# A change to a kernel

A Trainium2 kernel in raw Bass. Each change is traced through the code before it is run; then its result is given, and at the end why.

## The inputs

From the reference program:

~~~python
D_MODEL = 1024
BATCH = 1
SEQ = 256
DEPTH = 2
N_MIXERS = 2
N_ATTN_LAYERS = (DEPTH + 1) // 2
N_SGU_LAYERS = DEPTH // 2
N_HEADS = 16
N_KV_HEADS = 4
HEAD_DIM = 64
Q_PER_KV = N_HEADS // N_KV_HEADS
WINDOW = 128
BLOCK = 128
Q_DIM = N_HEADS * HEAD_DIM
KV_DIM = N_KV_HEADS * HEAD_DIM
QKV_DIM = Q_DIM + 2 * KV_DIM
ALIBI_MAX_BIAS = 8.0
CHUNK = 128
SGU_HALF = 3 * D_MODEL
N_SGU_GROUPS = 8
SGU_GROUP_DIM = SGU_HALF // N_SGU_GROUPS
D_FF = 2816
CONV_WIDTH = 3
EPS = 1e-6
DEPTH_2 = 1
D_SSM = D_MODEL
SSM_HEAD_DIM = 64
SSM_HEADS = D_SSM // SSM_HEAD_DIM
SSM_GROUPS = 2
SSM_STATE = 128
CONV_WIDTH_2 = 5
D_XBC = D_SSM + 2 * SSM_GROUPS * SSM_STATE
ATTN_HEAD_DIM = 64
ATTN_HEADS = D_MODEL // ATTN_HEAD_DIM
ATTN_KV_HEADS = 4
D_ATTN = ATTN_HEADS * ATTN_HEAD_DIM
D_KV = ATTN_KV_HEADS * ATTN_HEAD_DIM
D_MIX = D_SSM + D_ATTN
D_FF_2 = 4 * D_MODEL
IN_SIZES = (D_SSM, D_XBC, 2 * SSM_HEADS, D_ATTN, D_KV, D_KV)
D_IN = sum(IN_SIZES)
_drawn_inputs = setup_inputs
def setup_inputs(seed=0):
    out = dict(first_inputs(seed))
    for name, value in second_inputs(seed + 1).items():
        if name != "x":
            out[name + "_2"] = value
    return out
def setup_inputs(seed=0):
    import zlib
    import numpy as np
    out = dict(_drawn_inputs(seed))
    spreads = {}
    factors = {'sgu_ln_g': 3.365,
     'sgu_ln_b': 8.0,
     'ffn_conv_b': 3.192,
     'conv_b_2': 8.0,
     'd_skip_2': 5.5,
     'ssm_norm_2': 2.898,
     'attn_sink_2': 8.0,
     'norm_mlp_post_2': 3.059}
    for name, (base, spread) in spreads.items():
        noise = np.random.default_rng([zlib.crc32(name.encode()), seed]).standard_normal(out[name].shape)
        drawn = base * np.exp(spread * noise) if base else spread * noise
        out[name] = __import__('jax').numpy.asarray(drawn.astype(out[name].dtype))
    for name, factor in factors.items():
        out[name] = (out[name] * factor).astype(out[name].dtype)
    return out
~~~

## The kernel

This version passes the check below. Parts that the changes do not touch are left out, as marked.

~~~python
import math
from collections import namedtuple
import concourse.bass as bass
import numpy as np
from concourse import mybir
F32 = mybir.dt.float32
F32R = mybir.dt.float32r
ACT = mybir.ActivationFunctionType
ALU = mybir.AluOpType
AX = mybir.AxisListType
P = 128
SEQ = 256
TT = SEQ // P
D = 1024
KT = D // P
EPS = 1e-6
HEADS, KV_HEADS, DH = 16, 4, 64
REP = HEADS // KV_HEADS
# ... lines 19 to 24 left out
FT = 2816 // P
# ... lines 26 to 31 left out
RING = 6
WARM_FIRST, WARM = 2, 4
HELD = 4
UNIT = 1024
# ... lines 36 to 38 left out
N_SGV = N_FFN0 + 3 * FT
# ... lines 40 to 42 left out
N_MIX = N_FFN1 + 3 * FT
# ... lines 44 to 64 left out
def build(nc, w, x_in, cols_in, misc_in, tables_in, rows_in, ws_in, wdt_in, out):
# ... lines 66 to 72 left out
    w_hi = sb("w_hi", [P, RING, UNIT], F32R)
    w_lo = sb("w_lo", [P, RING, UNIT], F32R)
    x = sb("x", [P, TT, D])
    both = sb("both", [P, 2, 2 * KT, SEQ], F32R)
    a_hi, a_lo = both[:, 0], both[:, 1]
# ... lines 78 to 82 left out
    wdt_hi = sb("wdt_hi", [P, KT, 32], F32R)
    wdt_lo = sb("wdt_lo", [P, KT, 32], F32R)
# ... lines 85 to 87 left out
    ps = nc.alloc_psum_tensor("ps", [P, 8, 512], F32)
# ... lines 89 to 100 left out
    raw_loaded = [sem(f"raw_loaded{s}") for s in range(RING)]
    hi_done = sem("hi_done")
    lo_done = sem("lo_done")
    unit_used = sem("unit_used")
# ... lines 105 to 110 left out
    def hi_of(act, n, i=0):
        s = n % RING
        act.wait_ge(raw_loaded[s], 16 * (n // RING + 1) + 16 * i)
        if n >= RING:
            act.wait_ge(unit_used, n - RING + 1 + RING * i)
        act.activation(w_hi[:, s, :], raw[:, s, :], ACT.Copy).then_inc(hi_done, 1)
    def lo_of(dve, n, i=0):
        s = n % RING
        dve.wait_ge(hi_done, n + 1 + RING * i)
        dve.tensor_tensor(w_lo[:, s, :], raw[:, s, :], w_hi[:, s, :].bitcast(F32),
                          ALU.subtract).then_inc(lo_done, 1)
    act_at, dve_at = [0], [0]
    def hi_to(act, n):
        while act_at[0] <= min(n, UNITS - 1):
            hi_of(act, act_at[0])
            act_at[0] += 1
    def lo_to(dve, n):
        while dve_at[0] <= min(n, UNITS - 1):
            lo_of(dve, dve_at[0])
            dve_at[0] += 1
    def three(pe, o, l_hi, l_lo, r_hi, r_lo, first, last):
        pe.matmul(o, l_hi, r_hi, start=first, stop=False)
        pe.matmul(o, l_hi, r_lo, start=False, stop=False)
        return pe.matmul(o, l_lo, r_hi, start=False, stop=last)
    def features(pe, n, o, i=0, pre=None):
        s = n % RING
        pe.wait_ge(lo_done, n + 1 + RING * i)
        for k in range(KT):
            if pre is not None:
                pe.wait_ge(pre.lo, pre.base + k + 1)
            c = slice(k * P, (k + 1) * P)
            mm = three(pe, o, w_hi[:, s, c], w_lo[:, s, c], a_hi[:, k, :], a_lo[:, k, :],
                       k == 0, k == KT - 1)
        mm.then_inc(unit_used, 1)
    def features_apart(pe, n, bank, i=0, pre=None):
        s = n % RING
        pe.wait_ge(lo_done, n + 1 + RING * i)
        for k in range(KT):
            if pre is not None:
                pe.wait_ge(pre.lo, pre.base + k + 1)
            for low in ((False, True), (True, False))[k % 2]:
                if low:
                    mm = pe.matmul(ps[:, bank, 0:SEQ], w_lo[:, s, tile(k)], a_hi[:, k, :], start=False, stop=False)
                else:
# ... lines 155 to 179 stand in the diff
        for k in range(nk):
            if pre is not None:
                pe.wait_ge(pre.lo, pre.base + k0 + k + 1)
            c = slice(k * width, (k + 1) * width)
            for tt in tiles:
                t = slice(tt * P, (tt + 1) * P)
                mm = three(pe, o[tt], a_hi[:, k0 + k, t], a_lo[:, k0 + k, t],
                           w_hi[:, s, c], w_lo[:, s, c], k0 + k == 0, k0 + k == KT - 1)
        if tiles[-1] == TT - 1:
            mm.then_inc(unit_used, 1)
    def accumulate(pe, n, slot, first, last, i=0, tiles=range(TT), cs=range(2)):
        s = n % RING
        if tiles[0] == 0 and cs[0] == 0:
            pe.wait_ge(lo_done, n + 1 + RING * i)
        for tt in tiles:
# ... lines 195 to 200 left out
        if tiles[-1] == TT - 1 and cs[-1] == 1:
            mm.then_inc(unit_used, 1)
        return mm
    pre_sems = signals("pre", "sum mean root inv scaled turned hi lo")
    post_sems = signals("post", "part base term sum root inv added")
    next_sems = signals("next", "sum root inv turned hi lo row row_out")
    Norm = namedtuple("Norm", "n sum mean root inv scaled turned hi lo")
    Pre = namedtuple("Pre", "lo base")
# ... lines 209 to 211 left out
    def turn_pe(pe, q, base=4, tiles=range(KT)):
# ... lines 213 to 219 left out
    def keep_warm(pe, products, bank, *after):
        pe.wait_ge(*after)
# ... lines 222 to 224 left out
        for tt in range(TT):
# ... lines 226 to 253 left out
    def turned(k, base=4):
# ... lines 255 to 257 left out
    def halves_act(act, q, g, base=4, tiles=range(KT), slot=0):
        for k in tiles:
            act.wait_ge(q.turned, KT // 2 * q.n + k // 2 + 1)
            act.activation(a_hi[:, slot + k, :], turned(k, base), ACT.Copy, scale=gain(g, k)).then_inc(q.hi, 1)
    def halves_dve(dve, q, g, base=4, tiles=range(KT), slot=0):
        for k in tiles:
            dve.wait_ge(q.hi, KT * q.n + k // 2 * 2 + 2)
            dve.scalar_tensor_tensor(a_lo[:, slot + k, :], turned(k, base), gain(g, k),
                                     a_hi[:, slot + k, :].bitcast(F32), ALU.mult,
                                     ALU.subtract).then_inc(q.lo, 1)
    def update(n, n_last, power):
        return Update(n, n_last, power, *post_sems, next_sems)
# ... lines 270 to 275 left out
    def factors_dve(dve, u):
        n = sum(v.power > 0 for v in updates[:u.n])
        dve.wait_ge(u.next.inv, TT * u.n)
        r, f = st[:, 14:14 + TT], st[:, FACTOR:FACTOR + TT]
        if u.power == 2:
            dve.tensor_tensor(f, r, r, ALU.mult).then_inc(factor_ready, 1)
        else:
            dve.tensor_copy(f, r).then_inc(factor_ready, 1)
        dve.wait_ge(factor_ready, 2 * n + 1)
        dve.scalar_tensor_tensor(st[:, FACTOR_SQ:FACTOR_SQ + TT], f, 1.0 / D, f, ALU.mult,
                                 ALU.mult).then_inc(factor_ready, 1)
    def factors_there(eng, u):
        if u.power:
            eng.wait_ge(factor_ready, 2 * sum(v.power > 0 for v in updates[:u.n + 1]))
    acc = [ps[:, 2 * tt:2 * tt + 2, :].rearrange("p a b -> p (a b)") for tt in range(TT)]
    def acc_ready(eng, u, tt, h):
        if tt and h:
            eng.wait_ge(unit_used, u.n_last + 1)
        else:
            eng.wait_ge(u.part, 2 * u.n + tt + 1)
    def after(u):
        return Pre(u.next.lo, 2 * KT * u.n + KT)
    def tile(tt):
        return slice(tt * P, (tt + 1) * P)
    def held_pe(pe, u, held, ready, turn_early):
        for tt, cs in ((0, (0, 1)), (1, (0,)), (1, (1,))):
            for n, slot in held:
                if tt == 0:
                    ready(slot)
                mm = accumulate(pe, n, slot, False, n == u.n_last, tiles=(tt,), cs=cs)
                if turn_early and tt and cs[0] and n == held[1][0]:
                    turn_tile_pe(pe, u, 0)
            if not (tt and cs[0]):
                mm.then_inc(u.part, 1)
    def spun(u, tt, k):
        right = (6, 7, 2, 3) if u.n in (0, 2) else (6, 7, 1, 2)
        bank, c = right[k // 2] if tt else 4 + k // 4, k % 2 if tt else k % 4
# ... lines 313 to 320 stand in the diff
    def row_pe(pe, u, bank):
        for tt in range(TT):
            pe.wait_ge(u.next.inv, TT * u.n + tt + 1)
            mm = pe.matmul(ps[:, bank, tile(tt)], st[:, 14 + tt:15 + tt].to_broadcast([P, P]), ident,
                           start=True, stop=True)
        mm.then_inc(u.next.row, 1)
    def row_dve(dve, rows, bank):
        dve.wait_ge(next_sems.row, rows)
        dve.tensor_copy(ROW, ps[:, bank, 0:SEQ]).then_inc(next_sems.row_out, 1)
        dve.wait_ge(next_sems.row_out, rows)
    def square_act(act, u, tt, h=None):
# ... lines 332 to 335 left out
    def root_act(act, u, tt):
        if tt:
            act.wait_ge(u.base, u.n + 1)
# ... lines 339 to 343 left out
    def next_act(act, u, tt):
        act.wait_ge(u.added, 4 * u.n + 2 * tt + 2)
        act.activation(junk[:, :], x[:, tt, :], ACT.Square,
                       accum_out=st[:, 8 + tt:9 + tt]).then_inc(u.next.sum, 1)
        act.wait_ge(u.next.sum, TT * u.n + tt + 1)
        act.activation(st[:, 12 + tt:13 + tt], st[:, 8 + tt:9 + tt], ACT.Sqrt, bias=EPS_COL,
                       scale=1.0 / D).then_inc(u.next.root, 1)
    def hi_tile_act(act, u, tt, g, tiles=range(KT)):
        for k in tiles:
            act.wait_ge(u.next.turned, KT * (TT * u.n + tt) + spun_with(tt, k))
            act.activation(a_hi[:, k, tile(tt)], spun(u, tt, k), ACT.Copy,
                           scale=gain(g, k)).then_inc(u.next.hi, 1)
    def lo_tile_dve(dve, u, tt, g):
        for k in range(KT):
            dve.wait_ge(u.next.hi, KT * (TT * u.n + tt) + spun_with(tt, k))
            dve.scalar_tensor_tensor(a_lo[:, k, tile(tt)], spun(u, tt, k), gain(g, k),
                                     a_hi[:, k, tile(tt)].bitcast(F32), ALU.mult,
                                     ALU.subtract).then_inc(u.next.lo, 1)
    def term_dve(dve, u, tt, h, r):
# ... lines 363 to 365 left out
        if tt and h == 0:
            dve.tensor_scalar(st[:, 24:25], st[:, 22:23], mean_scale(u, tt), EPS, ALU.mult,
                              ALU.add).then_inc(u.base, 1)
# ... lines 369 to 384 left out
    def half(h):
        return slice(h * D // 2, (h + 1) * D // 2)
# ... lines 387 to 417 stand in the diff
        term_dve(dve, u, 1, 0, r)
# ... lines 419 to 431 stand in the diff
            row_dve(dve, rows, 2)
        lo_to(dve, u.n_last + ahead)
    def last_update_act(act, u):
        act.preload_act_table(ACT.Sqrt)
# ... lines 436 to 441 left out
        for tt in range(TT):
# ... lines 443 to 447 left out
    def ffn_sems(name):
        return signals(name, "gate_part gate_summed copied conv gelu part summed product hi lo")
    def f_g(n0, t):
        return n0 + (2 * t if t < 2 else 3 * t - 2 if t < FT - 1 else 3 * t - 3)
    def f_out(n0, t):
        return n0 + (3 * t + 6 if t < FT - 4 else 2 * FT + t)
    def f_slot(t):
        return KT + (t % 2 if t < FT - 2 else t - FT + 4)
    def ffn_in_pe(pe, f, n0, t, i=0):
        if t >= 3:
            pe.wait_ge(f.summed, t - 1 + 2 * i)
        g_bank, u_bank = f_banks(t, i)
# ... lines 460 to 471 stand in the diff
        accumulate(pe, f_out(n0, 0), f_slot(0), True, False)
        ffn_in_pe(pe, f, n0, 3)
        pe.wait_ge(f.lo, 2)
        accumulate(pe, f_out(n0, 1), f_slot(1), False, False)
        with pe.Fori(0, (FT - 6) // 2) as i:
            for t in (4, 5):
                ffn_in_pe(pe, f, n0, t, i)
                pe.wait_ge(f.lo, t - 1 + 2 * i)
                accumulate(pe, f_out(n0, t - 2), f_slot(t), False, False, i)
        ffn_in_pe(pe, f, n0, FT - 2)
        ffn_in_pe(pe, f, n0, FT - 1)
        held = [(f_out(n0, t), f_slot(t)) for t in range(FT - HELD, FT)]
        held_pe(pe, following, held, lambda slot: pe.wait_ge(f.lo, FT - HELD + [s for _, s in held].index(slot) + 1), turn_early)
    def ffn_act_step(act, f, n0, t, i, split):
        b = t % 2
        act.wait_ge(unit_used, f_g(n0, t) + 1 + RING * i)
        if t >= 2:
            act.wait_ge(f.gate_summed, t - 1 + 2 * i)
        act.activation(F_GP[:, b, :], ps[:, f_banks(t, i)[0], SEQ:2 * SEQ], ACT.Copy).then_inc(f.gate_part, 1)
        split(0)
        act.wait_ge(f.conv, 3 * t + 3 + 6 * i)
        if t >= 2:
            act.wait_ge(f.product, t - 1 + 2 * i)
        act.activation(F_GL[:, b, :], F_CV[:, b, :], ACT.Gelu_apprx_tanh).then_inc(f.gelu, 1)
        act.wait_ge(unit_used, f_g(n0, t) + 2 + RING * i)
        if t >= 2:
            act.wait_ge(f.summed, t - 1 + 2 * i)
        act.activation(F_UP[:, b, :], ps[:, f_banks(t, i)[1], SEQ:2 * SEQ], ACT.Copy).then_inc(f.part, 1)
        split(1)
        act.wait_ge(f.product, t + 1 + 2 * i)
        if 2 <= t < FT - 2:
            act.wait_ge(unit_used, f_out(n0, t - 2) + 1 + RING * i)
        act.activation(a_hi[:, f_slot(t), :], F_PR[:, b, :], ACT.Copy).then_inc(f.hi, 1)
        split(2)
    def ffn_dve_step(dve, f, n0, layer, t, i, split):
# ... lines 507 to 529 left out
        dve.tensor_tensor(F_PR[:, b, :], F_GL[:, b, :], F_US[:, b, :], ALU.mult).then_inc(f.product, 1)
        split(1)
        dve.wait_ge(f.hi, t + 1 + 2 * i)
        dve.tensor_tensor(a_lo[:, f_slot(t), :], F_PR[:, b, :], a_hi[:, f_slot(t), :].bitcast(F32),
                          ALU.subtract).then_inc(f.lo, 1)
        split(2)
    def ffn_run(eng, step, half_of, half_to, at, n0):
        half_to(eng, n0 + 5)
        for t in range(2):
            step(t, 0, lambda j, t=t: half_to(eng, n0 + 6 + 2 * t + min(j, 1)))
        for t in range(2, 4):
            step(t, 0, lambda j, t=t: half_to(eng, f_g(n0, t) + 6 + j))
        with eng.Fori(0, (FT - 6) // 2) as i:
            for t in (4, 5):
                step(t, i, lambda j, t=t: half_of(eng, f_g(n0, t) + 6 + j, i))
        at[0] = f_g(n0, FT - 3) + 9
# ... lines 546 to 551 stand in the diff
    A_Q, A_K, A_V = cut(3072, QT, SEQ), cut(5120, KVT, SEQ), cut(5632, TT, KV_HEADS * DH)
    def qk_bank(j):
        return 4 + j % 4 if j else 0
    def qk1_pe(pe, j, pre=None):
        if j >= 4:
            pe.wait_ge(at1.qk, j - 3)
        features(pe, N_QKV1 + j, ps[:, qk_bank(j), 0:SEQ], pre=pre)
# ... lines 559 to 561 left out
    def qk1_dve(dve, j):
        dve.wait_ge(unit_used, N_QKV1 + j + 1)
# ... lines 564 to 568 left out
    def v1_dve(dve):
        dve.wait_ge(unit_used, N_QKV1 + QKT + 2)
        for tt in range(TT):
# ... lines 572 to 576 left out
        at, off = [], 0
# ... lines 578 to 586 left out
    def attn_pe(pe, q, first):
        seen, at, width = attn_plan(first)
        def scores(g, r):
            if g >= 1:
                pe.wait_ge(q.biased, REP * (g - 1) + r + 2)
            for b in range(TT):
                keys = seen[b]
                for half in range(2):
                    rows = slice(DH * half, DH * half + DH)
# ... lines 596 to 610 left out
        def values(h):
            g, r = h // REP, h % REP
            pe.wait_ge(q.copied, h + 2)
            if g >= 2 and r == 0:
                pe.wait_ge(q.lo, g - 1)
# ... lines 616 to 627 left out
    def attn_act(act, q, first):
        seen, at, width = attn_plan(first)
        def exponentials(g, heads=range(REP)):
            if heads[0] == 0:
# ... lines 632 to 634 left out
                act.activation(stq[:, g % 2, 3, :], stq[:, g % 2, 2, :], ACT.Exp).then_inc(q.exp, 1)
# ... lines 636 to 641 left out
        def copy(h):
# ... lines 643 to 645 left out
            act.activation(A_PT[:, h % 4, 0:width], ps[:, 4 + h % 2, 0:width],
                           ACT.Copy).then_inc(q.copied, 1)
        def high(g):
            act.wait_ge(q.out, REP * (g + 1))
            t = (KT if first else 0) + 2 * g
            act.activation(a_hi[:, t:t + 2, :].rearrange("p a b -> p (a b)"), ps[:, 6 + g % 2, :],
                           ACT.Copy).then_inc(q.hi, 1)
        return AttnAct(exponentials, copy, high)
    def attn_normalise(eng, q, first, g, b, done):
        seen, at, width = attn_plan(first)
        s = A_S[:, g % 3, :, at[b]:at[b] + P * len(seen[b])]
        inv = stq[:, g % 2, 6, b * REP:(b + 1) * REP].rearrange("p (r a) -> p r a", a=1)
        eng.wait_ge(q.den, 2 * g + 2)
        eng.tensor_tensor(s, s, inv.to_broadcast([P, REP, P * len(seen[b])]), ALU.mult).then_inc(done, 1)
    def attn_dve(dve, q, first, m_sink):
        seen, at, width = attn_plan(first)
# ... lines 662 to 674 left out
        def stats(g):
# ... lines 676 to 680 left out
            both = sink.rearrange("p (a r) -> p a r", a=1).to_broadcast([P, TT, REP])
            two = lambda k: stat(k).rearrange("p (b r) -> p b r", b=TT)
            dve.tensor_tensor(two(0), two(0), both, ALU.max).then_inc(q.stat, 1)
            dve.wait_ge(q.stat, 3 * g + 1)
            dve.tensor_scalar(stat(1), stat(0), -1.0, None, ALU.mult).then_inc(q.stat, 1)
            dve.tensor_tensor(two(2), both, two(0), ALU.subtract).then_inc(q.stat, 1)
# ... lines 687 to 699 left out
        def low(g):
            dve.wait_ge(q.hi, g + 1)
            t = (KT if first else 0) + 2 * g
            dve.tensor_tensor(a_lo[:, t:t + 2, :].rearrange("p a b -> p (a b)"), ps[:, 6 + g % 2, :],
                              a_hi[:, t:t + 2, :].rearrange("p a b -> p (a b)").bitcast(F32),
                              ALU.subtract).then_inc(q.lo, 1)
        return AttnDve(biased, stats, maxima, divide, low)
    def wo1(pe, k):
        pe.wait_ge(at1.lo, k // 2 + 1)
# ... lines 709 to 711 left out
    def bias1_act(act):
        act.activation(B_ONE, ident, ACT.Copy).then_inc(bias_hi, 1)
        act.wait_ge(row_loaded[0], 16)
        act.activation(B_HI, row[:, 0, :], ACT.Copy).then_inc(bias_hi, 1)
# ... lines 716 to 724 left out
    def attn1_pe(pe):
        at = attn_pe(pe, at1, True)
# ... lines 727 to 779 left out
        held_pe(pe, updates[0], [(N_WO1 + k, KT + k) for k in range(KT - HELD, KT)],
                lambda slot: pe.wait_ge(at1.lo, (slot - KT) // 2 + 1), True)
    def attn1_act(act):
        at = attn_act(act, at1, True)
# ... lines 784 to 819 left out
        at = attn_dve(dve, at1, True, M_SINK1)
# ... lines 821 to 875 left out
    g_sem = signals("sgu", "v u u_part u_summed u_scaled masked rows rows_out stat square root centre vn mixed affine gated product hi lo")
    UB = (7, 0, 3)
    VB = ((0, 3), (4, 5), (1, 2))
    def sgu_v_pe(pe, c, units=range(4), pre=None, tiles=range(TT)):
        if c >= 3:
            pe.wait_ge(g_sem.v, 2 * (c - 2))
        b = VB[c % 3]
        for k in units:
            tokens(pe, N_SGV + 4 * c + k, [ps[:, b[0], :], ps[:, b[1], :]], 2 * k, 2, 512, pre=pre, tiles=tiles)
    def sgu_spatial(pe, j, i=0):
# ... lines 886 to 888 left out
        for c in range(TT):
            g = j // 3
            rhs = G_WS[:, g, :] if isinstance(i, int) else \
                G_WS[:, bass.ds(g + 2 * i, 1), :].rearrange("p a t -> p (a t)")
            mm = pe.matmul(ps[:, 4 + j % 3, c * P:(c + 1) * P], G_VN[:, j % 3, c, :], rhs,
# ... lines 894 to 903 stand in the diff
            mm = pe.matmul(ps[:, 6 + h, :], one, G_WS[:, 4 * h:4 * h + 4, :], start=True, stop=True)
        mm.then_inc(g_sem.rows, 1)
        sgu_v_pe(pe, 2)
        pe.wait_ge(g_sem.rows_out, 1)
        row_pe(pe, u, 6)
        for c in range(3, 6):
            sgu_v_pe(pe, c)
# ... lines 911 to 926 left out
        def out_tile(j, i=0):
            pe.wait_ge(g_sem.lo, j + 1 + 6 * i)
            accumulate(pe, N_SGO + j, s_slot(j), j == 0, j == SGT - 1, i)
        pe.wait_ge(g_sem.lo, 1)
        for tt in range(TT):
# ... lines 932 to 941 left out
        def held_ready(slot):
            j = [s_slot(q) for q in range(SGT - HELD, SGT)].index(slot) + SGT - HELD
            pe.wait_ge(g_sem.lo, j + 1)
# ... lines 945 to 951 left out
    def sgu_act(act):
# ... lines 953 to 963 left out
        for c in range(SGC):
            if c == 2:
                act.wait_ge(g_sem.rows, 1)
                act.activation(G_R.rearrange("p a b -> p (a b)"), ps[:, 6:8, :].rearrange("p a b -> p (a b)"),
                               ACT.Copy).then_inc(g_sem.rows_out, 1)
            hi_to(act, N_SGV + 4 * c + 8)
            for tt in range(TT):
                act.wait_ge(unit_used, N_SGV + 4 * c + 4)
                if c == 0:
                    act.wait_ge(next_sems.inv, TT * updates[1].n + tt + 1)
# ... lines 974 to 979 left out
        def pair(p, i, split):
            for k in range(2):
                m = 2 * p + k
                act.wait_ge(unit_used, N_SGU + m + 1 + 6 * i)
                if m >= 2:
                    act.wait_ge(g_sem.u_summed, m - 1 + 6 * i)
                act.activation(pad[:, k, 2:2 + SEQ], ps[:, UB[m % 3], SEQ:2 * SEQ], ACT.Copy).then_inc(g_sem.u_part, 1)
# ... lines 987 to 989 left out
            act.activation(u, u, ACT.Gelu_apprx_tanh).then_inc(g_sem.u, 1)
# ... lines 991 to 999 left out
        def high(j, i=0):
            act.wait_ge(g_sem.product, j + 1 + 6 * i)
            if 3 <= j < SGT - 1:
                act.wait_ge(unit_used, N_SGO + j - 2 + 6 * i)
            act.activation(a_hi[:, s_slot(j), :], G_PR[:, j % 3, :], ACT.Copy).then_inc(g_sem.hi, 1)
# ... lines 1005 to 1020 left out
        act_at[0] = N_SGO
# ... lines 1022 to 1033 left out
        act_at[0] = N_SGO + 24
# ... lines 1035 to 1040 left out
    def sgu_dve(dve):
# ... lines 1042 to 1093 left out
        def gate(j, i=0):
# ... lines 1095 to 1101 left out
            if j >= 3:
                dve.wait_ge(g_sem.lo, j - 2 + 6 * i)
# ... lines 1104 to 1108 left out
            dve.tensor_tensor(G_PR[:, b, :], G_PR[:, b, :], u, ALU.mult).then_inc(g_sem.product, 1)
        def low(j, i=0):
            dve.wait_ge(g_sem.hi, j + 1 + 6 * i)
            dve.tensor_tensor(a_lo[:, s_slot(j), :], G_PR[:, j % 3, :],
                              a_hi[:, s_slot(j), :].bitcast(F32), ALU.subtract).then_inc(g_sem.lo, 1)
# ... lines 1114 to 1116 left out
        dve_at[0] = N_SGO
# ... lines 1118 to 1133 left out
        dve_at[0] = N_SGO + 24
# ... lines 1135 to 1161 left out
    x_sem = signals("xbc", "copied first conv silu turned moved")
# ... lines 1163 to 1177 left out
    def segment_act(act, j, d):
        act.wait_ge(d_sem.step, 13)
# ... lines 1180 to 1213 left out
        at = x_unit[FILL.index(name)] + 1 if n < 4 else N_SCAN + SCAN_UNITS.index(name)
# ... lines 1215 to 1218 left out
    def z_act(act, c):
        act.wait_ge(unit_used, z_used(c))
        for tt in range(TT):
# ... lines 1222 to 1227 left out
    def query_dve(dve, q, name):
        j = int(name[1:])
        dve.wait_ge(unit_used, query_at(name) + 1)
# ... lines 1231 to 1234 left out
    def mixer_in_pe(pe, u, q):
        def turn(i):
            if i not in turns:
# ... lines 1238 to 1243 stand in the diff
                mm = pe.transpose(ps[:, 6 + n % 2, tt * P:(tt + 1) * P],
                                  xbc_dst(i)[:, tt * P:(tt + 1) * P], ident)
            mm.then_inc(x_sem.turned, 1)
        def v(tt, pre):
# ... lines 1248 to 1264 stand in the diff
                dt_sums_pe(pe)
                products_pe(pe, 0)
            if i == 6:
# ... lines 1268 to 1276 left out
    def scan_turn_pe(pe, i):
        n = turns.index(i)
        pe.wait_ge(x_sem.silu, i + 1)
        pe.wait_ge(x_sem.moved, n - 1)
        for tt in range(TT):
            mm = pe.transpose(ps[:, 6 + n % 2, tt * P:(tt + 1) * P], xbc_dst(i)[:, tt * P:(tt + 1) * P], ident)
        mm.then_inc(x_sem.turned, 1)
    def move_act(act, i):
# ... lines 1285 to 1289 left out
        act.activation(dst, ps[:, 6 + n % 2, 0:SEQ].rearrange("p (a b) -> p a b", a=TT),
                       ACT.Copy).then_inc(x_sem.moved, 1)
    def mixer_in_act(act):
# ... lines 1293 to 1301 left out
            if i >= 2 and X_ORDER[i] < 8 and X_ORDER[i - 2] < 8:
                act.wait_ge(x_sem.turned, turns.index(i - 2) + 1)
            act.activation(xbc_dst(i), S_CV[:, i % 2, :], ACT.Silu).then_inc(x_sem.silu, 1)
# ... lines 1305 to 1310 stand in the diff
            if i >= 1:
                silu(i - 1)
            first_tap(i)
            if i == 0:
                dt_act(act)
            if i == 1:
                dt_log_act(act)
                act.preload_act_table(ACT.Silu)
# ... lines 1319 to 1323 left out
        act.preload_act_table(ACT.Exp)
    def mixer_in_dve(dve, q, u):
        dve.wait_ge(next_sems.inv, TT * (u.n + 1))
        for tt in range(TT):
# ... lines 1328 to 1339 stand in the diff
            dve.wait_ge(unit_used, x_unit[i] + 1)
            if i >= 2:
                dve.wait_ge(x_sem.conv, 4 * i - 4)
                dve.wait_ge(x_sem.first, i - 1)
            dve.tensor_tensor(pad[:, b, 2:2 + SEQ], ps[:, x_bank(i), 0:SEQ], ROW, ALU.mult).then_inc(x_sem.copied, 1)
            if i < XT - 1:
                lo_to(dve, x_unit[i] + 5)
# ... lines 1347 to 1354 left out
            if FILL[i]:
                lo_to(dve, x_unit[i] + 6)
# ... lines 1357 to 1364 left out
    dts = sb("dts", [P, 12, 64])
    ex = sb("ex", [P, 4, HEADS])
    ea = sb("ea", [P, 32])
# ... lines 1368 to 1379 stand in the diff
            mm = pe.transpose(ps[:, 1, SEQ + 32 * tt:SEQ + 32 * (tt + 1)], DT_T[0:32, tt * P:(tt + 1) * P],
                              ident[0:32, 0:32])
# ... lines 1382 to 1388 stand in the diff
        for n, (m, c, d) in enumerate(((gt, 0, 0), (lt, 1, 1), (ge, 0, 1), (le, 1, 0))):
            mm = pe.matmul(ps[:, 1, 128 + 16 * n:144 + 16 * n], m, da[:, c, 16 * d:16 * d + 16],
                           start=True, stop=True)
        mm.then_inc(d_sem.sums, 1)
    def dt_act(act):
        act.wait_ge(d_sem.step, 3)
        act.activation(dts[:, V_E, :], dts[:, V_NEG, :], ACT.Exp).then_inc(d_sem.exp, 1)
        act.activation(ea[:, :], misc[:, M_ALOG:M_ALOG + 32], ACT.Exp).then_inc(d_sem.exp, 1)
        act.preload_act_table(ACT.Ln)
    def dt_log_act(act):
        act.wait_ge(d_sem.step, 4)
        act.activation(dts[:, V_L, :], dts[:, V_U, :], ACT.Ln).then_inc(d_sem.ln, 1)
    def decay_act(act):
        act.wait_ge(d_sem.sums, 1)
        act.activation(ex[:, :, :].rearrange("p a b -> p (a b)"), ps[:, 1, 128:192], ACT.Exp).then_inc(d_sem.decay, 1)
    def dt_dve(dve):
# ... lines 1405 to 1407 left out
        step = [0]
        def then(ins):
            ins.then_inc(d_sem.step, 1)
            step[0] += 1
            dve.wait_ge(d_sem.step, step[0])
        def before():
            dve.wait_ge(d_sem.turned, 1)
# ... lines 1415 to 1418 left out
        def between():
            dve.wait_ge(d_sem.exp, 2)
# ... lines 1421 to 1426 left out
        def behind():
            dve.wait_ge(d_sem.ln, 1)
            then(dve.tensor_tensor(v(V_D), v(V_L), v(V_EQ), ALU.add))
            then(dve.tensor_tensor(v(V_T), v(V_T), v(V_D), ALU.mult))
            then(dve.scalar_tensor_tensor(v(V_DT), v(V_A), 0.0, v(V_T), ALU.max, ALU.add))
            then(dve.scalar_tensor_tensor(two(V_DA), two(V_DT), -1.0, row32(ea, 0), ALU.mult, ALU.mult))
# ... lines 1433 to 1442 left out
    def scan_pool(pool):
        for n in range(4):
            if n == 0:
                pool.wait_ge(x_sem.moved, 6)
            if n == 2:
                pool.wait_ge(x_sem.moved, 10)
# ... lines 1449 to 1453 left out
    def scan_pe(pe):
# ... lines 1455 to 1493 left out
        pe.wait_ge(x_sem.moved, 9)
        z_pe(pe, 4)
        pe.wait_ge(x_sem.moved, 10)
# ... lines 1497 to 1502 left out
        pe.wait_ge(d_sem.decay, 1)
# ... lines 1504 to 1525 left out
    def scan_act(act):
        def exponential(j):
# ... lines 1528 to 1530 left out
            act.activation(S_E[:, j % 2, :], ps[:, 4 + j % 2, :], ACT.Exp).then_inc(s_sem.exp, 1)
        def state_out(k):
# ... lines 1533 to 1535 left out
            act.activation(S_ST[:, k % 2, :], ps[:, STATE_BANK, :], ACT.Copy).then_inc(s_sem.state_out, 1)
# ... lines 1537 to 1575 left out
    def scan_dve(dve):
# ... lines 1577 to 1618 left out
        dve.wait_ge(x_sem.moved, 9)
        dve.wait_ge(d_sem.decay, 1)
# ... lines 1621 to 1661 left out
    def wo2(pe, k):
        if k >= KT:
            pe.wait_ge(at2.lo, (k - KT) // 2 + 1)
        accumulate(pe, N_WO2 + k, (k + KT) % (2 * KT), k == 0, k == 2 * KT - 1)
    def attn2_pe(pe):
        at = attn_pe(pe, at2, False)
# ... lines 1668 to 1685 left out
        pe.wait_ge(mix.lo, KT * mix.n + 4)
# ... lines 1687 to 1691 left out
        pe.wait_ge(mix.lo, KT * (mix.n + 1))
# ... lines 1693 to 1730 left out
        pe.wait_ge(at2.lo, KT // 2)
        held_pe(pe, updates[4], [(N_WO2 + k, k - KT) for k in range(2 * KT - HELD, 2 * KT)], lambda slot: None, True)
    def attn2_act(act):
        at = attn_act(act, at2, False)
# ... lines 1735 to 1784 left out
        at = attn_dve(dve, at2, False, M_SINK2)
# ... lines 1786 to 1833 left out
    m_sem = signals("mlp", "part summed square hi lo")
    def m_up(t):
        return N_MLP + (t if t < 2 else 2 * t - 2 if t < MT - 1 else 2 * t - 3)
    def m_down(t):
        return N_MLP + (2 * t + 3 if t < MT - HELD else MT + t)
# ... lines 1839 to 1845 stand in the diff
                pe.wait_ge(m_sem.summed, t - 2 + 3 * i)
            features_apart(pe, m_up(t), m_bank(t, i), i)
# ... lines 1848 to 1855 stand in the diff
                up(t, i)
                down(t - 2, i)
        up(MT - 2)
        up(MT - 1)
# ... lines 1860 to 1866 stand in the diff
                act.wait_ge(m_sem.summed, t - 2 + 3 * i)
            act.activation(M_PT[:, t % 3, :], ps[:, m_bank(t, i), SEQ:2 * SEQ], ACT.Copy).then_inc(m_sem.part, 1)
            split(0)
            act.wait_ge(m_sem.square, t + 1 + 3 * i)
            if 3 <= t < MT - 1:
# ... lines 1872 to 1879 stand in the diff
                              ALU.add).then_inc(m_sem.summed, 1)
            dve.wait_ge(m_sem.summed, t + 1 + 3 * i)
            dve.scalar_tensor_tensor(M_PR[:, t % 3, :], M_RL[:, t % 3, :], 0.0, M_RL[:, t % 3, :],
                                     ALU.max, ALU.mult).then_inc(m_sem.square, 1)
            split(0)
            dve.wait_ge(m_sem.hi, t + 1 + 3 * i)
# ... lines 1886 to 1895 stand in the diff
        at[0] = UNITS
        for t in range(MT - 2, MT):
            step(t, 0, lambda j: None)
    first, mix = Norm(0, *pre_sems), Norm(1, *pre_sems)
    updates = [update(n, begins - 1, power)
               for n, (begins, power) in enumerate(((N_FFN0, 0), (N_SGV, 1), (N_FFN1, 0), (N_MIX, 1), (N_MLP, 0), (UNITS, 2)))]
# ... lines 1902 to 1905 left out
    with nc.Block() as block:
        @block.sync
        def _(sp):
# ... lines 1909 to 1912 left out
            with sp.Fori(0, UNITS // RING - 1) as i:
                for s in range(RING):
                    sp.wait_ge(lo_done, s + 1 + RING * i)
# ... lines 1916 to 1956 left out
        def _(act):
            act.dma_start(ident, tables_in[:, T_ID:T_ID + P]).then_inc(ident_loaded, 16)
            act.dma_start(cols[:], cols_in).then_inc(cols_loaded, 16)
            act.preload_act_table(ACT.Sqrt)
            norm_act(act, first, lambda tt: x[:, tt, :], lambda tt: (x_loaded[tt], 16), 8)
            hi_to(act, 1)
# ... lines 1963 to 1966 left out
            hi_to(act, 5)
            attn1_act(act)
            act.wait_ge(late_loaded, 64)
# ... lines 1970 to 1988 stand in the diff
            norm_dve(dve, first, 8)
            scale_dve(dve, first, 8, x)
            lo_to(dve, 1)
            dve.wait_ge(cols_loaded, 16)
            halves_dve(dve, first, 0)
            attn1_dve(dve)
# ... lines 1995 to 2017 stand in the diff
            keep_warm(pe, WARM_FIRST, 7, ident_loaded, 16)
            for tt in range(TT):
# ... lines 2020 to 2022 left out
            ffn_pe(pe, ffn[0], N_FFN0, updates[0], updates[1])
            sgu_pe(pe, updates[1])
            ffn_pe(pe, ffn[1], N_FFN1, updates[2], updates[3])
            mixer_in_pe(pe, updates[3], at2)
            scan_pe(pe)
            attn2_pe(pe)
            mlp_pe(pe, updates[4], updates[5])
# ... lines 2030 to 2067 left out
    before = np.where(f > p, p + P - f, FAR)
# ... lines 2069 to 2084 left out
def layouts(v):
# ... lines 2086 to 2089 left out
    up, down = as_features(v["w_up_2"][0]), as_rows(v["w_down_2"][0])
# ... lines 2091 to 2115 left out
    rows = np.stack([v["attn_b_o"][0], v["norm_mix_post"][0], v["norm_ffn_post"][0], v["norm_mix_post"][1],
# ... lines 2117 to 2121 left out
~~~

## The check

Each version is built for the chip and then run in the instruction-level simulator with its race detector on. The run must end, and the outputs must be finite and agree with the reference within bounds. A version can fail by a data race, a semaphore race, a deadlock, NaN or inf, wrong values, a read of memory that it has not written, or a refusal by the build. The simulator fills memory that was never written with NaN and refuses most reads of bytes that still belong to an earlier tile.

## Change 1, to the kernel above

~~~diff
--- before.py
+++ after.py
@@ -155,25 +155,33 @@
                     mm = pe.matmul(ps[:, bank, :].rearrange("p (h t) -> p h t", h=2), w_hi[:, s, tile(k)],
                                    both[:, :, k, :], start=k == 0, stop=k == KT - 1)
         mm.then_inc(unit_used, 1)
-    def features_tile(pe, n, bank, tt, pre, ks=range(KT)):
-        s = n % RING
-        pe.wait_ge(lo_done, n + 1)
+    def high_tile(pe, n, bank, tt, ks):
+        pe.wait_ge(hi_done, n + 1)
         o = ps[:, bank, :].rearrange("p (h t) -> p h t", h=2)
         for k in ks:
-            pe.wait_ge(pre.lo, pre.base + k + 1)
-            c = slice(k * P, (k + 1) * P)
-            pe.matmul(o[:, :, tile(tt)], w_hi[:, s, c], both[:, :, k, tile(tt)], start=k == 0, stop=False)
-            mm = pe.matmul(o[:, 0, tile(tt)], w_lo[:, s, c], a_hi[:, k, tile(tt)], start=False, stop=k == KT - 1)
-        if tt == TT - 1:
-            mm.then_inc(unit_used, 1)
-    def entry_pe(pe, u, n, banks):
-        early, late = (Pre(u.next.lo, KT * (TT * u.n + tt)) for tt in range(TT))
-        features_tile(pe, n, banks[0], 0, early)
-        features_tile(pe, n + 1, banks[1], 0, early, range(KT // 2))
-        turn_tile_pe(pe, u, 1)
-        features_tile(pe, n + 1, banks[1], 0, early, range(KT // 2, KT))
-        features_tile(pe, n, banks[0], 1, late)
-        features_tile(pe, n + 1, banks[1], 1, late)
+            pe.matmul(o[:, :, tile(tt)], w_hi[:, n % RING, tile(k)], both[:, :, k, tile(tt)], start=k == 0 and tt == 0,
+                      stop=False)
+    def low_pe(pe, n, bank):
+        pe.wait_ge(lo_done, n + 1)
+        for k in range(KT):
+            mm = pe.matmul(ps[:, bank, 0:SEQ], w_lo[:, n % RING, tile(k)], a_hi[:, k, :], start=False, stop=k == KT - 1)
+        mm.then_inc(unit_used, 1)
+    def entry_pe(pe, u, n0, banks):
+        last = len(banks) - 1
+        for k in range(KT):
+            pe.wait_ge(u.next.lo, KT * TT * u.n + k + 1)
+            for j in range(2):
+                high_tile(pe, n0 + j, banks[j], 0, (k,))
+        for j in range(2, last):
+            high_tile(pe, n0 + j, banks[j], 0, range(KT))
+        high_tile(pe, n0 + last, banks[last], 0, range(5))
+        turn_tile_pe(pe, u, 1, range(KT // 2))
+        high_tile(pe, n0 + last, banks[last], 0, range(5, KT))
+        turn_tile_pe(pe, u, 1, range(KT // 2, KT))
+        for k in range(KT):
+            pe.wait_ge(u.next.lo, KT * TT * u.n + KT + k + 1)
+            for j in range(last + 1):
+                high_tile(pe, n0 + j, banks[j], 1, (k,))
     def tokens(pe, n, o, k0, nk, width, i=0, pre=None, tiles=range(TT)):
         s = n % RING
         pe.wait_ge(lo_done, n + 1 + RING * i)
@@ -313,8 +321,8 @@
         return ps[:, bank, c * P:(c + 1) * P]
     def spun_with(tt, k):
         return k // 2 * 2 + 2 if tt else k // 4 * 4 + 4
-    def turn_tile_pe(pe, u, tt):
-        for k in range(KT):
+    def turn_tile_pe(pe, u, tt, ks=range(KT)):
+        for k in ks:
             if k % 4 == 0:
                 pe.wait_ge(u.added, 4 * u.n + 2 * tt + k // 4 + 1)
             pe.transpose(spun(u, tt, k), x[:, tt, k * P:(k + 1) * P], ident).then_inc(u.next.turned, 1)
@@ -387,31 +395,25 @@
     def next_inverse(dve, u, tt):
         dve.wait_ge(u.next.root, TT * u.n + tt + 1)
         dve.reciprocal(st[:, 14 + tt:15 + tt], st[:, 12 + tt:13 + tt]).then_inc(u.next.inv, 1)
-    def update_act(act, u, g, following, early, ahead=RING):
+    def update_act(act, u, g, following, ahead=RING, late=False):
         act.preload_act_table(ACT.Sqrt)
         square_act(act, u, 0)
         root_act(act, u, 0)
         square_act(act, u, 1, 0)
+        hi_to(act, u.n_last + 3)
         hi_tile_act(act, u, 0, g)
         square_act(act, u, 1, 1)
         root_act(act, u, 1)
-        if early:
-            hi_to(act, u.n_last + 3)
-            hi_tile_act(act, u, 1, g)
-            hi_to(act, u.n_last + 4)
-            next_act(act, u, 0)
-        else:
-            next_act(act, u, 0)
-            if ahead == HELD:
-                hi_to(act, u.n_last + 3)
-            hi_tile_act(act, u, 1, g)
-            if ahead == HELD:
-                hi_to(act, u.n_last + 4)
+        hi_to(act, u.n_last + 4)
+        hi_tile_act(act, u, 1, g)
+        if late:
+            return
+        next_act(act, u, 0)
         next_act(act, u, 1)
         if following is not None:
             act.preload_act_table(following)
         hi_to(act, u.n_last + ahead)
-    def update_dve(dve, u, g, r, early, rows=None, ahead=RING):
+    def update_dve(dve, u, g, r, rows=None, ahead=RING, late=False):
         term_dve(dve, u, 0, 0, r)
         term_dve(dve, u, 0, 1, r)
         add_dve(dve, u, 0)
@@ -419,13 +421,11 @@
         lo_tile_dve(dve, u, 0, g)
         term_dve(dve, u, 1, 1, r)
         add_dve(dve, u, 1)
-        if not early:
-            next_inverse(dve, u, 0)
         lo_tile_dve(dve, u, 1, g)
-        if early or ahead == HELD:
-            lo_to(dve, u.n_last + 4)
-        if early:
-            next_inverse(dve, u, 0)
+        lo_to(dve, u.n_last + 4)
+        if late:
+            return
+        next_inverse(dve, u, 0)
         next_inverse(dve, u, 1)
         if rows is not None:
             lo_to(dve, u.n_last + 5)
@@ -460,12 +460,15 @@
         features_apart(pe, f_g(n0, t), g_bank, i)
         features_apart(pe, f_g(n0, t) + 1, u_bank, i)
     def f_banks(t, i):
-        return (0, 1) if t == 0 and isinstance(i, int) else (4 + t % 2, 6 + t % 2)
+        return (0, 1) if t == 0 and isinstance(i, int) else ((6, 7), (5, 4))[t % 2]
     def ffn_pe(pe, f, n0, u, following, turn_early=True):
-        entry_pe(pe, u, n0, f_banks(0, 0))
-        features_apart(pe, f_g(n0, 1), f_banks(1, 0)[0])
+        banks = (*f_banks(0, 0), *f_banks(1, 0))
+        entry_pe(pe, u, n0, banks)
+        low_pe(pe, n0, banks[0])
+        low_pe(pe, n0 + 1, banks[1])
         row_pe(pe, u, 2)
-        features_apart(pe, f_g(n0, 1) + 1, f_banks(1, 0)[1])
+        low_pe(pe, n0 + 2, banks[2])
+        low_pe(pe, n0 + 3, banks[3])
         ffn_in_pe(pe, f, n0, 2)
         pe.wait_ge(next_sems.row_out, f_row[f])
         pe.wait_ge(f.lo, 1)
@@ -546,6 +549,8 @@
         for t in range(FT - 2, FT):
             step(t, 0, lambda j, t=t: half_to(eng, f_g(n0, t) + 6 + min(j, 1)))
     def ffn_act(act, f, n0):
+        hi_to(act, n0 + 5)
+        act.preload_act_table(ACT.Gelu_apprx_tanh)
         ffn_run(act, lambda t, i, s: ffn_act_step(act, f, n0, t, i, s), hi_of, hi_to, act_at, n0)
     def ffn_dve(dve, f, n0, layer):
         ffn_run(dve, lambda t, i, s: ffn_dve_step(dve, f, n0, layer, t, i, s), lo_of, lo_to, dve_at, n0)
@@ -894,10 +899,29 @@
                            start=True, stop=True)
         mm.then_inc(g_sem.mixed, 1)
     def sgu_pe(pe, u):
+        def v_high(k):
+            n, o = N_SGV + k // 2, ps[:, VB[0][0], :]
+            pe.wait_ge(hi_done, n + 1)
+            w = w_hi[:, n % RING, k % 2 * 512:k % 2 * 512 + 512]
+            pe.matmul(o, a_hi[:, k, tile(0)], w, start=False, stop=False)
+            pe.matmul(o, a_lo[:, k, tile(0)], w, start=False, stop=False)
+        def v_rest(j):
+            n = N_SGV + j
+            pe.wait_ge(lo_done, n + 1)
+            for k in (2 * j, 2 * j + 1):
+                pe.matmul(ps[:, VB[0][0], :], a_hi[:, k, tile(0)], w_lo[:, n % RING, k % 2 * 512:k % 2 * 512 + 512],
+                          start=False, stop=k == KT - 1)
+            sgu_v_pe(pe, 0, (j,), after(u), (1,))
         sgu_v_pe(pe, 0, range(2), Pre(u.next.lo, 2 * KT * u.n), (0,))
-        turn_tile_pe(pe, u, 1)
+        v_high(4)
+        turn_tile_pe(pe, u, 1, range(KT // 2))
+        v_high(5)
+        turn_tile_pe(pe, u, 1, range(KT // 2, KT))
+        v_high(6)
+        v_high(7)
         sgu_v_pe(pe, 0, range(2), after(u), (1,))
-        sgu_v_pe(pe, 0, range(2, 4), after(u))
+        v_rest(2)
+        v_rest(3)
         sgu_v_pe(pe, 1)
         pe.wait_ge(g_sem.masked, 1)
         for h in range(2):
@@ -1238,6 +1262,8 @@
                 return
             n = turns.index(i)
             pe.wait_ge(x_sem.silu, i + 1)
+            if n == 0:
+                pe.wait_ge(next_sems.row_out, 4)
             if n >= 2:
                 pe.wait_ge(x_sem.moved, n - 1)
             for tt in range(TT):
@@ -1248,17 +1274,19 @@
             for h in range(2):
                 tokens(pe, N_MIX + h, [ps[:, b, 0:256] for b in V_BANKS], 4 * h, 4, 256, pre=pre, tiles=(tt,))
         v(0, Pre(u.next.lo, 2 * KT * u.n))
-        turn_tile_pe(pe, u, 1)
+        dt_pe(pe, u, 0, range(KT // 2))
+        turn_tile_pe(pe, u, 1, range(KT // 2))
+        dt_pe(pe, u, 0, range(KT // 2, KT))
+        turn_tile_pe(pe, u, 1, range(KT // 2, KT))
         v(1, after(u))
-        dt_pe(pe)
+        dt_pe(pe, u, 1)
         for i in range(XT):
             if i >= 2:
                 pe.wait_ge(x_sem.copied, i - 1)
             features(pe, x_unit[i], ps[:, x_bank(i), 0:SEQ])
             if i == 0:
-                row_pe(pe, u, 2)
+                row_pe(pe, u, 6)
                 dt_turn_pe(pe)
-                pe.wait_ge(next_sems.row_out, 4)
             if i >= 2:
                 turn(i - 2)
             if i == 4:
@@ -1305,6 +1333,7 @@
         for i in range(XT):
             if i == 0:
                 dt_move_act(act)
+                act.preload_act_table(ACT.Exp)
             hi_to(act, x_unit[i] + (6 if FILL[i] else 5))
             if i >= 2:
                 move_act(act, i - 2)
@@ -1328,12 +1357,13 @@
             dve.wait_ge(unit_used, N_MIX + 2)
             dve.tensor_scalar(A_V[:, tt, :], ps[:, V_BANKS[tt], 0:256], st[:, 14 + tt:15 + tt], None,
                               ALU.mult).then_inc(q.v, 1)
+        lo_to(dve, N_MIX + 5)
         dt_before, dt_between, dt_behind = dt_dve(dve)
         for i in range(XT):
             if i and FILL[i - 1] in QUERIES:
                 query_dve(dve, q, FILL[i - 1])
             if i == 0:
-                row_dve(dve, 4, 2)
+                row_dve(dve, 4, 6)
                 dt_before()
             c = C_XBC + 6 * X_ORDER[i]
             b = i % 2
@@ -1368,12 +1398,14 @@
     d_sem = signals("dt", "w_hi w_lo product moved turned step exp ln sums decay")
     V_A, V_NEG, V_E, V_U, V_L, V_D, V_EQ, V_D2, V_RD, V_T, V_DT, V_DA = range(12)
     DT_T = cut(2048, SEQ)
-    def dt_pe(pe):
+    def dt_pe(pe, u, tt, ks=range(KT)):
         pe.wait_ge(d_sem.w_lo, 1)
-        for k in range(KT):
-            mm = three(pe, ps[0:32, 1, 0:SEQ], wdt_hi[:, k, :], wdt_lo[:, k, :], a_hi[:, k, :], a_lo[:, k, :],
-                       k == 0, k == KT - 1)
-        mm.then_inc(d_sem.product, 1)
+        for k in ks:
+            pe.wait_ge(u.next.lo, KT * (TT * u.n + tt) + k + 1)
+            mm = three(pe, ps[0:32, 5, tile(tt)], wdt_hi[:, k, :], wdt_lo[:, k, :], a_hi[:, k, tile(tt)],
+                       a_lo[:, k, tile(tt)], k == 0, k == KT - 1)
+        if tt == TT - 1:
+            mm.then_inc(d_sem.product, 1)
     def dt_turn_pe(pe):
         pe.wait_ge(d_sem.moved, 1)
         for tt in range(TT):
@@ -1382,7 +1414,7 @@
         mm.then_inc(d_sem.turned, 1)
     def dt_move_act(act):
         act.wait_ge(d_sem.product, 1)
-        act.activation(DT_T[0:32, :], ps[0:32, 1, 0:SEQ], ACT.Copy).then_inc(d_sem.moved, 1)
+        act.activation(DT_T[0:32, :], ps[0:32, 5, 0:SEQ], ACT.Copy).then_inc(d_sem.moved, 1)
     def dt_sums_pe(pe):
         pe.wait_ge(d_sem.step, 13)
         da = dts[:, V_DA, :].rearrange("p (a b) -> p a b", a=TT)
@@ -1839,7 +1871,7 @@
     def m_slot(t):
         return KT + (t % 3 if t < MT - 1 else 3)
     def m_bank(t, i=0):
-        return 4 + t % 3 if t or not isinstance(i, int) else 0
+        return (6, 5, 4)[t % 3] if t or not isinstance(i, int) else 0
     def mlp_pe(pe, u, following):
         def up(t, i=0):
             if t >= 4:
@@ -1848,8 +1880,10 @@
         def down(t, i=0):
             pe.wait_ge(m_sem.lo, t + 1 + 3 * i)
             accumulate(pe, m_down(t), m_slot(t), t == 0, False, i)
-        entry_pe(pe, u, m_up(0), (m_bank(0), m_bank(1)))
-        up(2)
+        banks = [m_bank(t) for t in range(3)]
+        entry_pe(pe, u, m_up(0), banks)
+        for t in range(3):
+            low_pe(pe, m_up(t), banks[t])
         down(0)
         with pe.Fori(0, (MT - 5) // 3) as i:
             for t in (3, 4, 5):
@@ -1860,7 +1894,7 @@
         held = [(m_down(t), m_slot(t)) for t in range(MT - HELD, MT)]
         held_pe(pe, following, held,
                 lambda slot: pe.wait_ge(m_sem.lo, MT - HELD + [s for _, s in held].index(slot) + 1), False)
-    def mlp_act(act):
+    def mlp_act(act, u):
         def step(t, i, split):
             act.wait_ge(unit_used, m_up(t) + 1 + RING * i)
             if t >= 3:
@@ -1872,8 +1906,11 @@
                 act.wait_ge(unit_used, m_down(t - 3) + 1 + RING * i)
             act.activation(a_hi[:, m_slot(t), :], M_PR[:, t % 3, :], ACT.Copy).then_inc(m_sem.hi, 1)
             split(1)
-        mlp_steps(act, step, hi_of, hi_to, act_at)
-    def mlp_dve(dve):
+        def behind(t):
+            if t < TT:
+                next_act(act, u, t)
+        mlp_steps(act, step, behind, hi_of, hi_to, act_at)
+    def mlp_dve(dve, u):
         def step(t, i, split):
             dve.wait_ge(m_sem.part, t + 1 + 3 * i)
             dve.tensor_tensor(M_RL[:, t % 3, :], ps[:, m_bank(t, i), 0:SEQ], M_PT[:, t % 3, :],
@@ -1886,10 +1923,16 @@
             dve.tensor_tensor(a_lo[:, m_slot(t), :], M_PR[:, t % 3, :], a_hi[:, m_slot(t), :].bitcast(F32),
                               ALU.subtract).then_inc(m_sem.lo, 1)
             split(1)
-        mlp_steps(dve, step, lo_of, lo_to, dve_at)
-    def mlp_steps(eng, step, half_of, half_to, at):
+        def behind(t):
+            if t == 2:
+                next_inverse(dve, u, 0)
+                next_inverse(dve, u, 1)
+                factors_dve(dve, updates[5])
+        mlp_steps(dve, step, behind, lo_of, lo_to, dve_at)
+    def mlp_steps(eng, step, behind, half_of, half_to, at):
         for t in range(3):
             step(t, 0, lambda j, t=t: half_to(eng, N_MLP + 4 + 2 * t + j))
+            behind(t)
         with eng.Fori(0, (MT - 5) // 3) as i:
             for t in (3, 4, 5):
                 step(t, i, lambda j, t=t: half_of(eng, m_up(t) + 6 + j, i))
@@ -1970,19 +2013,19 @@
             act.activation(wdt_hi[:], wdt[:], ACT.Copy).then_inc(d_sem.w_hi, 1)
             hi_to(act, N_FFN0 + 1)
             act.wait_ge(pad_ready, 2)
-            update_act(act, updates[0], 1, ACT.Gelu_apprx_tanh, False, HELD)
+            update_act(act, updates[0], 1, None, HELD)
             ffn_act(act, ffn[0], N_FFN0)
-            update_act(act, updates[1], 2, ACT.Gelu_apprx_tanh, True)
+            update_act(act, updates[1], 2, ACT.Gelu_apprx_tanh)
             sgu_act(act)
-            update_act(act, updates[2], 3, ACT.Gelu_apprx_tanh, False, HELD)
+            update_act(act, updates[2], 3, None, HELD)
             ffn_act(act, ffn[1], N_FFN1)
-            update_act(act, updates[3], 4, ACT.Exp, False)
+            update_act(act, updates[3], 4, None)
             mixer_in_act(act)
             scan_act(act)
             attn2_act(act)
             hi_to(act, N_MLP + 1)
-            update_act(act, updates[4], 5, None, True, HELD)
-            mlp_act(act)
+            update_act(act, updates[4], 5, None, HELD, True)
+            mlp_act(act, updates[4])
             last_update_act(act, updates[5])
         @block.vector
         def _(dve):
@@ -1995,23 +2038,22 @@
             dve.wait_ge(d_sem.w_hi, 1)
             dve.tensor_tensor(wdt_lo[:], wdt[:], wdt_hi[:].bitcast(F32), ALU.subtract).then_inc(d_sem.w_lo, 1)
             lo_to(dve, N_FFN0 + 1)
-            update_dve(dve, updates[0], 1, 1, False, 1, HELD)
+            update_dve(dve, updates[0], 1, 1, 1, HELD)
             dve.wait_ge(pad_ready, 2)
             factors_dve(dve, updates[1])
             ffn_dve(dve, ffn[0], N_FFN0, 0)
-            update_dve(dve, updates[1], 2, 2, True)
+            update_dve(dve, updates[1], 2, 2)
             sgu_dve(dve)
-            update_dve(dve, updates[2], 3, 3, False, 3, HELD)
+            update_dve(dve, updates[2], 3, 3, 3, HELD)
             factors_dve(dve, updates[3])
             ffn_dve(dve, ffn[1], N_FFN1, 1)
-            update_dve(dve, updates[3], 4, 4, False)
+            update_dve(dve, updates[3], 4, 4, None, HELD)
             mixer_in_dve(dve, at2, updates[3])
             scan_dve(dve)
             attn2_dve(dve)
             lo_to(dve, N_MLP + 1)
-            update_dve(dve, updates[4], 5, 5, True, None, HELD)
-            factors_dve(dve, updates[5])
-            mlp_dve(dve)
+            update_dve(dve, updates[4], 5, 5, None, HELD, True)
+            mlp_dve(dve, updates[4])
             last_update_dve(dve, updates[5], 6)
         @block.tensor
         def _(pe):
~~~

### Trace

1. Hunks in order.
 - `features_tile` is replaced by `high_tile` (waits `hi_done`) and `low_pe` (waits `lo_done`, increments `unit_used`). `entry_pe` is rewritten over a list of banks.
 - `turn_tile_pe` gains `ks`.
 - `update_act` and `update_dve` lose `early`, move `hi_to` before `hi_tile_act(act, u, 0, g)`, and gain `late`.
 - `f_banks` becomes (6,7)/(5,4), and `ffn_pe` is reordered.
 - `ffn_act` gains `hi_to` and a table preload.
 - `sgu_pe` gains `v_high` and `v_rest` on bank `VB[0][0]` = 0.
 - The mixer splits `dt_pe` per tile, moves it to bank 5, and moves the row to bank 6.
 - `m_bank` becomes (6,5,4). The MLP gets `low_pe` and a `behind` hook that runs `next_act`, `next_inverse` and `factors_dve`.
 - The block calls follow the new signatures.

2. `entry_pe` for FFN 0 uses banks (0,1,5,4). Could banks 5 and 4 still hold transposes of tile 0? `spun(u, 0, k)` lives in 4 + k//4. The first loop runs k = 0..7 with `pe.wait_ge(u.next.lo, KT * TT * u.n + k + 1)`, so all eight lo increments have arrived before j = 2 or 3 writes. Each lo follows its hi, so both readers are finished. The loop also covers the a_hi and a_lo operands of tile 0, and the second loop covers those of tile 1.

3. Accumulation flags in `high_tile`: `start=k == 0 and tt == 0`. On the first matmul, start clears the bits of the whole bank, as the Trainium skill's PSUM page says. Tile 1's columns are untouched until tt = 1, where the bit is clear, so k = 0 overwrites and later k add. `low_pe` then adds onto columns 0..255, whose bits are set. The sums are right.

4. Deadlock question for the earlier `hi_to(act, u.n_last + 3)`. With n = N_FFN0+2, `hi_of` waits `unit_used` ≥ N_FFN0-3, which is the first held unit. That unit increments in the last pass of `held_pe`, before `turn_tile_pe(pe, u, 0)` waits on `added`. For n_last + 4 the second held unit is needed, and it also comes before the turn. The PE's wait for `hi_done` N_FFN0+4 needs `root_act(act, u, 1)`, which depends on the held passes and on `u.base`, neither of which lies behind that wait. No cycle appears.

5. FFN banks afterwards: t = 2 uses (6,7), whose tile 1 transposes were read before the second loop of `entry_pe` ended. t = 3 uses (5,4) behind `f.summed` ≥ 2. At the tail, t = 21 uses (5,4) and `turn_early` writes 4 and 5. The tt = 0 pass has already waited `f.lo` for every held slot, so those banks have been read.

6. `sgu_pe`, u = updates[1]. The opening call is `sgu_v_pe(pe, 0, range(2), Pre(u.next.lo, 2 * KT * u.n), (0,))`. It runs units 0 and 1, with k0 = 0 and 2 and nk = 2. The waits in `tokens` are `pre.base + k0 + k + 1`, that is base+1, +2, +3, +4. The PE therefore knows that lo 0..3 of tile 0 are done, no more.

7. Next comes `v_high(4)`. Its lines: `pe.wait_ge(hi_done, n + 1)` with n = N_SGV + 2, then matmuls reading `a_hi[:, 4, tile(0)]` and `a_lo[:, 4, tile(0)]`. There is no wait on `u.next.lo` or `u.next.hi`. Who writes these bytes? `hi_tile_act` on ACT writes a_hi for k = 4 after `turned` reaches 8. `lo_tile_dve` writes a_lo for k = 4 after `hi` reaches base+8 (`spun_with(0, 4)` = 8) and only then raises lo to base+5.

8. Can the `hi_done` wait stand in for it? `update_act` now issues `hi_to(act, u.n_last + 3)`, which makes unit N_SGV+2, before `hi_tile_act(act, u, 0, g)`. So `hi_done` = N_SGV+3 is reached before any a_hi of this update is written. It orders nothing about a_hi[4], and it never said anything about DVE's a_lo.

9. Can `lo_done` stand in? The opening `tokens` calls wait for N_SGV+1 and N_SGV+2. `ffn_run` ends with `half_to(eng, f_g(n0, t) + 6 + min(j, 1))` at t = 21: f_g = n0+60, so unit n0+67. With N_SGV = N_FFN0 + 66 that is N_SGV+1, already split before the update begins. It gives no edge either.

10. Does the following turn help? `turn_tile_pe(pe, u, 1, range(KT // 2))` waits `u.added` ≥ 4n+3, which comes from the tile 1 addition, and `add_dve(dve, u, 1)` is issued after `lo_tile_dve(dve, u, 0, g)`. That shelters `v_high(5)`, (6) and (7) in practice. But `v_high(4)` stands before that turn on the PE queue, and the PE issues its matmuls in program order. So the k = 4 matmuls may read a_hi while ACT writes it and a_lo before DVE writes it. ACT can hardly be too far behind for a_hi, but DVE performs the k = 4 lo after signalling base+4, so the a_lo read is unordered with a write still to come.

11. Contents at that moment: a_hi and a_lo slot 4 hold earlier values from the previous normalised input, so the read is of written, finite bytes. A stale result would be wrong values, but the unordered access itself is the first fault.

12. Mixer: does `dt_pe(pe, u, 0, range(KT // 2))` overwrite bank 5 while tile 0's k = 4..7 transposes are there? `v(0, ...)` precedes it with h = 0, 1 and nk = 4, waiting up to base+8. Closed. Row in bank 6: the new `if n == 0: pe.wait_ge(next_sems.row_out, 4)` guards the first turn into bank 6. Whether `x_bank` and `V_BANKS` also reach banks 5 and 6 is defined in left-out lines.

13. MLP: banks 0, 5, 4 are written after their tile 0 readers, by the waits of step 2. t = 3 takes bank 6 after tile 1's lo waits. `down(0)` overwrites bank 0 only after `m_sem.lo` 1. The deferred `next_act` waits `u.added`, and its consumers `next_inverse` and `factors_dve` wait on `root` and `inv`. These close.

14. Weighing: most new accesses are covered by `u.next.lo` loops. `v_high(4)` is the exception. It reads slot 4 of both halves with only a weight semaphore before it, and no other PE wait before it reaches that far. No schedule supplies the missing edge, so a race detector should report it in the SGU mixer. Wrong values from stale a_lo would be the consequence behind it. The forecast is a data race on a_hi/a_lo between PE and ACT/DVE.

Verdict before the run: it fails with a data race (chance of passing: 8 in 100).

### Result

The version failed with a data race.

~~~text
RaceCondition: Single-core race (core 0)
READ(both) without proper synchronization with prior op WRITE(both) which is Activation instruction #284, but this READ is only synchronized with Activation instructions through #283.
Prior Instruction I-726 : ACT Activation wait:S[next_turned]>=24 out=[dt.float32r@both_set+1024:[[8192, 128], [1, 128]]] in=[dt.float32@ps_set+2560:[[4096, 128], [1, 128]], 0, dt.float32@cols_set+20:[[370, 128], [1, 1]], 0] func=ActivationFunctionType.Copy  update:S[next_hi]++1
Current Instruction I-5899 :  PE Matmult wait:S[hi_done]>=89 out=[dt.float32@ps_set:[[4096, 128], [1, 512]]] in=[dt.float32r@w_hi_set+4096:[[6144, 128], [1, 512]], dt.float32r@both_set+1024:[[8192, 128], [1, 128]]] start_tensor_calc=False stop_tensor_calc=False tile_size=(128, 128) tile_position=(0, 0) 
~~~

## Trying a fix

Steps 7 and 10 found it: `both_set+1024` is slot 4 of `a_hi`, written by ACT I-726 and read by PE I-5899, whose only wait is `hi_done` >= 89. `v_high` must wait for `u.next.lo` at base + k + 1, covering both halves.

~~~diff
--- before.py
+++ after.py
@@ -902,4 +902,5 @@
         def v_high(k):
             n, o = N_SGV + k // 2, ps[:, VB[0][0], :]
+            pe.wait_ge(u.next.lo, 2 * KT * u.n + k + 1)
             pe.wait_ge(hi_done, n + 1)
             w = w_hi[:, n % RING, k % 2 * 512:k % 2 * 512 + 512]
~~~

Each `lo` increment follows the DVE write, which itself waited for the ACT write, so both operands of every `v_high` are ordered. Tile 0 was transposed in `held_pe` before `sgu_pe` begins, and its halves need nothing from the tile 1 turn, so the new wait closes no cycle. What remains is a hidden second fault: the bank moves in the mixer and the delayed `next_act` in the MLP touch left-out lines such as `x_bank` and `junk`. Chance of passing: 82 in 100.

The patched version failed with a data race.

~~~text
PsumBankConflict: PSUM bank conflict (core 0): PE WRITE(ps) and the earlier Activation READ(ps) both use PSUM bank 5, partitions 0-31, and nothing orders them: the earlier instruction is Activation instruction #988 and engine PE is only synchronized with Activation instructions through #984. Two engines may not access one 2048-byte PSUM bank within the same 32-partition quadrant at the same time, reads included and whether or not their bytes overlap (here partitions 0-127 on Activation and 0-127 on PE): the bank is one single-ported RAM per partition and the hardware does not arbitrate. On trn2 the NEFF runs to completion and NRT reports TRAINIUM_NC_ERROR_TYPE_PSUM_COLLISION (NRT_EXEC_COMPLETED_WITH_ERR, code 1004), a colliding read can return corrupted data and a colliding Activation or DVE write is mostly dropped; measured for every pairing of a PE write, an Activation read or write and a DVE read or write in one block, clean across quadrants and across banks. Order the two with a semaphore wait, or put them on different banks. (neuron-cc's scheduler fences such pairs, in a pass co
~~~

### A second try, on top of the first

The first fault is gone: the added wait clears the SGU, and a fault it hid shows, later in the run. ACT #988 reads PSUM bank 5 while PE knows ACT only through #984. The MLP passes `entry_pe` the banks 0, 5, 4, and its first loop interleaves `banks[0]` and `banks[1]`, so bank 5 is written at k = 0 after one `lo`. By `spun_with`, that `lo` proves hi for k = 0..3 only; `spun(u, 0, k)` keeps k = 4..7 in bank 5, whose last read is four instructions later, exactly 984 to 988. Step 2 covers FFN banks 0 and 1; step 13 wrongly extends it. Only banks outside 4 and 5 may be interleaved; the others must follow all eight waits. Counting them in `entry_pe` leaves the FFN order unchanged.

~~~diff
--- before.py
+++ after.py
@@ -169,9 +169,10 @@
     def entry_pe(pe, u, n0, banks):
         last = len(banks) - 1
+        paced = sum(bank < 4 for bank in banks)
         for k in range(KT):
             pe.wait_ge(u.next.lo, KT * TT * u.n + k + 1)
-            for j in range(2):
+            for j in range(paced):
                 high_tile(pe, n0 + j, banks[j], 0, (k,))
-        for j in range(2, last):
+        for j in range(paced, last):
             high_tile(pe, n0 + j, banks[j], 0, range(KT))
         high_tile(pe, n0 + last, banks[last], 0, range(5))
~~~

For the MLP `paced` is 1, so bank 5 is first written after the wait for the eighth `lo`, which follows every ACT and DVE read of tile 0's transposes; bank 4 comes later still. For both FFNs it is 2, as before. The matmuls and their start flags are the same, and the weight waits need only held units, so no cycle arises. The delayed `next_act` and `factors_dve` behind MLP steps remain the untested part. Chance of passing: 88 in 100.

The patched version passed the check.

The passing run, in the simulator and not on a chip, bears out both patches, which cure both faults: the first adds a wait, and the second moves bank 5 behind waits that were already there. The second gives up the interleaving of bank 5 in the MLP entry. "The others must follow all eight waits" is too strict: bank 4 holds k = 0 to 3, so four suffice. "Step 2 covers FFN banks 0 and 1" is wrong: step 2 clears banks 5 and 4, and banks 0 and 1 hold no transposes of tile 0. "need only held units" is false: units `N_MLP` and `N_MLP` + 1 reuse the slots of units used before the held four.

## Why change 1 failed

Two rules decide the two faults. The Trainium skill's architecture page says that engines run in parallel and synchronise only through semaphores, and calls unsynchronised access to the same memory a real hazard. Its PSUM page says that two engines may not access one bank and 32-partition quadrant at once, even in different columns.

Before the change, the opening SGU call read only k = 0 to 3 of tile 0. The k = 4 product came later, in `sgu_v_pe(pe, 0, range(2, 4), after(u))`, whose waits lie beyond all of tile 0's lo writes.

The MLP banks were protected by order too. `features_tile` ran bank 0 through all eight `pre.lo` waits before it started bank 5. The new first loop starts both at k = 0, while ACT and DVE still have transposes in bank 5 to read.

A chip could read stale halves in the SGU (not run). In the MLP it could raise the collision error, and matmul output could replace transposes before they are read.

The trace in hindsight. The forecast was right on the first fault. Steps 7 and 8 decided it. Step 10 guessed "ACT can hardly be too far behind for a_hi"; the reported pair is exactly that one. The a_lo pair it stressed is unordered too, but the message does not name it. Recounted and standing: unit N_FFN0 + 67 = N_SGV + 1, `added` 4n + 3, waits base+1 to base+4. Step 7's `turned` of 8 lacks the base of 16: the printed wait is 24.

Step 13's first sentence is false for bank 5, and with it step 14's "`v_high(4)` is the exception": the waits of step 2 are complete before j = 2 and 3, but `banks[1]` is written inside that loop, and in the MLP it is bank 5. The first run failed before reaching that code; the second stopped there.

Step 12 left `x_bank` and `V_BANKS` to unseen lines. The patched version keeps those mixer changes and passes, which settles that doubt for the simulator only.

To carry over. When a matmul is moved ahead of the wait that used to cover it, check that some wait, directly or through another engine, orders each operand and the bank it writes: a wait on a weight split that was issued before the activation halves are written does not order them, and a wait for one transpose does not free a bank that still holds others that have not been read.
